# A change to a kernel

A Trainium2 kernel in raw Bass. Each change is traced through the code before it is run; then its result is given, and at the end why.

## The inputs

From the reference program:

~~~python
D_MODEL = 1024
BATCH = 1
SEQ = 256
DEPTH = 2
DEC_BATCH = 8
DEC_SEQ = 1
PAST_LEN = 2048
PAGE_SIZE = 128
N_EVEN = (DEPTH + 1) // 2
N_ODD = DEPTH // 2
GLA_HEADS = 4
GLA_DV = D_MODEL // 2 // GLA_HEADS
GLA_DK = GLA_DV // 2
GLA_KW = GLA_HEADS * GLA_DK
GLA_VW = GLA_HEADS * GLA_DV
GLA_GATE_RANK = 16
GLA_TAU = 16.0
GLA_CHUNK = 16
CONV_CH = D_MODEL // 2
CONV_WIDTH = 31
IN0_SIZES = (GLA_KW, GLA_KW, GLA_VW, GLA_VW, GLA_GATE_RANK, 2 * CONV_CH)
IN0_WIDTH = sum(IN0_SIZES)
MIX0_WIDTH = GLA_VW + CONV_CH
POOL_WINDOWS = (2, 4, 8, 16)
POOL_GROUPS = len(POOL_WINDOWS)
POOL_GC = D_MODEL // POOL_GROUPS
POOL_BUF = max(POOL_WINDOWS) - 1
MOE_GROUPS = 4
MOE_EXPERTS = 4
MOE_TOPK = 2
MOE_FF = 512
ALPHA = (2 * DEPTH) ** 0.25
BETA = (8 * DEPTH) ** -0.25
LN_EPS = 1e-5
kernel_name = "hybrid_gla_conformer_pool_hmoe_step"
~~~

The reference program's inputs, by name, type and shape:

~~~text
x_prompt: float32 [1, 256, 1024]
x_sample: float32 [8, 1, 1024]
state_gla: float32 [1, 8, 4, 64, 128]
state_conv: float32 [1, 8, 30, 512]
state_pool: float32 [1, 8, 15, 1024]
c_prompt: float32 [1, 1024]
c_sample: float32 [8, 1024]
w_ada: float32 [2, 2, 1024, 3072]
b_ada: float32 [2, 2, 3072]
ln_g: float32 [2, 2, 1024]
ln_b: float32 [2, 2, 1024]
w_in_even: float32 [1, 1024, 2576]
w_a2: float32 [1, 16, 256]
b_a: float32 [1, 256]
gla_norm_g: float32 [1, 512]
conv_w: float32 [1, 31, 512]
conv_b: float32 [1, 512]
conv_ln_g: float32 [1, 512]
conv_ln_b: float32 [1, 512]
w_out_even: float32 [1, 1024, 1024]
w_grp_pool: float32 [1, 4, 256, 256]
pool_scale: float32 [1, 1024]
w_out_odd: float32 [1, 1024, 1024]
w_coarse: float32 [2, 1024, 4]
b_coarse: float32 [2, 4]
w_fine: float32 [2, 4, 1024, 4]
b_fine: float32 [2, 4, 4]
w_gate: float32 [2, 4, 4, 1024, 512]
w_up: float32 [2, 4, 4, 1024, 512]
w_down: float32 [2, 4, 4, 512, 1024]
~~~

## The kernel

This version passes the check below. Parts that the changes do not touch are left out, as marked.

~~~python
from contextlib import ExitStack
import numpy as np
import concourse.bass as bass
from concourse import mybir
F32 = mybir.dt.float32
I32 = mybir.dt.int32
BF16 = mybir.dt.bfloat16
ALU = mybir.AluOpType
ACT = mybir.ActivationFunctionType
AX_X = mybir.AxisListType.X
P = 128
D = 1024
KD = D // P
SEQ = 256
NS = 8
T = SEQ + NS
TT = 3
HEADS, DK, DV = 4, 64, 128
TAPS = 31
HIST = TAPS - 1
CC = 4
PBUF = 15
WINDOWS = (2, 4, 8, 16)
EXPERTS = 16
FF = 512
KF = FF // P
C = 32
MAXCH = EXPERTS + (2 * T) // C + 1
STEPS = (T + C - 1) // C
ALPHA = (2 * 2) ** 0.25
EPS = 1e-5
TAU = 16.0
LEVELS = 7
RAMP = 16
NONE = 8192.0
FAR = 1e30
ADA_UNITS, ADA_FRONT = 6, 4
PIECES = [(0, 0, 4), (0, 4, 6), (1, 0, 4), (1, 4, 6), (2, 0, 3), (2, 3, 4), (2, 4, 6), (3, 0, 4), (3, 4, 6)]
V_LNG, V_LNB, V_BA, V_GN, V_CB, V_CLG, V_CLB, V_PS, V_CW = 96, 128, 160, 162, 166, 170, 174, 178, 186
V_ALL = V_CW + TAPS * CC
K_ID, K_ONE, K_TRI = 0, 128, 256
K_MASK = 384
K_TOKENS = K_MASK + LEVELS * 128
K_SLOT = K_TOKENS + SEQ + 4 * NS
K_BASE = K_SLOT + C
K_NCH = K_BASE + MAXCH + 2
K_TOK = K_NCH + STEPS
K_RCNT = K_TOK + TT
K_SELB = K_RCNT + 4 * RAMP
K_SELP = K_SELB + NS * DK
K_SELC = K_SELP + 4 * NS
K_VALID = K_SELC + 2 * NS
K_DESC = K_VALID + TT
K_HEAD = K_DESC + 4
K_NONE = K_HEAD + 7
K_ALL = K_NONE + TT
NSLOT = 9
RING = 6
LATE0 = 3200
SETS = [[(4, 5, 0), (6, 7, 8), (1, 2, 3)], [(6, 7, 8), (0, 1, 2), (3, 4, 5)]]
# ... lines 61 to 73 left out
PLAN = load_plan()
SLOT = dict(PLAN)
SET_FILLS = [[1, 1], [2 + EXPERTS // 3, 1 + EXPERTS // 3]]
FILL = {n: [s for m, s in PLAN[:i + 1] if len(m) == 2].count(SLOT[n]) for i, (n, _) in enumerate(PLAN)}
ORDER = [n for n, _ in PLAN]
def last_held(name):
    return [n for n in ORDER[:ORDER.index(name)] if SLOT[n] == SLOT[name]][-1:]
# ... lines 81 to 117 left out
    def __init__(self, eng, sem):
        self.eng, self.sem, self.value, self.done = eng, sem, {}, []
    def __call__(self, ins, signal=None):
        s = self.sem if signal is None else signal
        ins.then_inc(s, 1)
        self.value[s.name] = self.value.get(s.name, 0) + 1
        self.done.append((s, self.value[s.name]))
        return ins
    def sync(self, back=0):
        if len(self.done) > back:
            self.eng.wait_ge(*self.done[-1 - back])
def build(nc, I, O):
    with ExitStack() as ctx:
        def sb(name, shape, dt=F32):
            return ctx.enter_context(nc.sbuf_tensor(name, shape, dt))
        def sem(name):
            return ctx.enter_context(nc.semaphore(name))
# ... lines 135 to 139 left out
        htm = sb("htm", [P, TT, D])
# ... lines 141 to 155 left out
        used = [0]
        def part(cols, restart=None):
            if restart is not None:
                used[0] = restart
            a = used[0]
            used[0] += cols
            assert used[0] <= 9152, used[0]
            return work[:, a:a + cols]
# ... lines 164 to 174 left out
        qt = af[:, 0:4 * SEQ].rearrange("p (a t) -> p a t", a=2)
        kt = htm[:, 2, :].rearrange("p (a t) -> p a t", a=2)
        att = t2f[:, 0:HEADS * 3 * P].rearrange("p (h b t) -> p h b t", h=HEADS, b=3)
        kltm = t2f[:, HEADS * (SEQ + P):HEADS * (SEQ + 2 * P)].rearrange("p (a n) -> p a n", a=4)
        vtm = af[:, 0:2 * FF].rearrange("p (a n) -> p a n", a=2)
        vstm = af[:, 2 * FF:3 * FF]
        cs = af[:, 0:2 * D].rearrange("p (a n) -> p a n", a=2)
        conv_prod = part(2 * FF).rearrange("p (a n) -> p a n", a=2)
        wrep = part(FF)
        alr = stat[:, :]
        asmp = part(2 * NS).rearrange("p (a t) -> p a t", a=2)
# ... lines 186 to 188 left out
        TAPPED = len(tapped)
        SHARED = [(c, j) for c in (1, 3) for j in range(TAPS)] + [(2, j) for j in range(TAPS - 4, TAPS)]
        NSHARED = len(SHARED)
# ... lines 192 to 195 left out
        walr = t2f[:, 1536 + SEQ:1536 + SEQ + KD * 16].rearrange("p (k n) -> p k n", k=KD)
        state = htm[:, 0:2, :].rearrange("p a (b n) -> p (a b) n", n=2 * DV)
        PW = 16 + SEQ
        pa = part(KD * PW, 0).rearrange("p (k t) -> p k t", k=KD)
        pb = part(KD * PW).rearrange("p (k t) -> p k t", k=KD)
        wgrp = part(4 * 2 * SEQ).rearrange("p (g c n) -> p g c n", g=4, c=2)
        pbuf = part(D)
        psmp = part(KD * NS).rearrange("p (k b) -> p k b", k=KD)
        prow = htm[:, 2, :]
        silu = part(P, 0)
        hid = part(P)
        hidt = part(P)
        ysb = part(2 * P)
        sct = part(SEQ + 4 * NS)
        smp = part(P)
        gath = part(2 * P)
        hgc = part(2 * P)
        both = part(2 * TT * C).rearrange("p (i t c) -> p i t c", i=2, t=TT)
        pk = part(TT * C).rearrange("p (t c) -> p t c", t=TT)
        NCH = MAXCH + 1
        hot_r = t1f[:, 0:2 * TT * C].rearrange("p (i t c) -> p i t c", i=2, t=TT)
        hot_b = t1f[:, 256:256 + 2 * TT * NCH].rearrange("p (i t c) -> p i t c", i=2, t=TT)
        hot_c = t1f[:, 512:512 + 4 * TT * NCH].rearrange("p (i t b c) -> p i t b c", i=2, t=TT, b=2)
        past = t1f[:, 1024:1024 + 2 * TT * (NCH + 1)].rearrange("p (i t c) -> p i t c", i=2, t=TT)
        over = t1f[:, 1280:1280 + EXPERTS * STEPS].rearrange("p (e j) -> p e j", j=STEPS)
# ... lines 221 to 239 left out
        assert used[0] <= LATE0
        outb = htm
        tab = [sb(f"chunk_table{l}", [P, EXPERTS + 1], I32) for l in range(2)]
        bounds = [sb(f"expert_bounds{l}", [P, 6], I32) for l in range(2)]
        onef = sb("onef", [P, EXPERTS])
        epsb = sb("epsb", [P, 1])
        rowsA = t2f[:, 0:3 * P].rearrange("p (a n) -> p a n", a=3)
        ident = con[:, K_ID:K_ID + P]
        ones = con[:, K_ONE:K_ONE + P]
        tri = con[:, K_TRI:K_TRI + P]
        tokens = con[:, K_TOKENS:K_TOKENS + SEQ + 4 * NS]
        banks = ctx.enter_context(nc.psum_tensor("bank", [P, 8, 512], F32))
        bank = [banks[:, i, :] for i in range(8)]
        ASIDE = (12, 13, 14, 22, 23)
        def ada_bank(i):
            if i in ASIDE:
                return bank[7][:, 2 * P:]
            return bank[7 if i < 2 * ADA_UNITS else 3]
        def ada_rows_bank(i):
            return bank[6 if i <= 2 * ADA_UNITS or i == 22 else 2]
        fold = cT[:, 9 * KD:9 * KD + 18].rearrange("p (h w) -> p h w", h=2)
        GFIN, ROUTE = bank[0][:, 0:2 * DV], bank[6][:, 256:512]
        RANKS = bank[0][:, 0:64]
        POOLED = bank[6][:, 0:KD * NS]
        LN_SUM, LN_VAR = [bank[i][:, 0:T] for i in (4, 0, 0, 0)], [bank[i][:, 0:T] for i in (5, 1, 1, 1)]
        GU, HT, TABS = bank[0][:, 0:2 * P], bank[0][:, 2 * P:3 * P], bank[0][:, 3 * P:4 * P]
        GATH, Y, TURN = bank[1][:, 0:2 * P], bank[1][:, 2 * P:4 * P], bank[7][:, 0:2 * P]
        SUM = [bank[2 + i // 2][:, SEQ * (i % 2):SEQ * (i % 2 + 1)] for i in range(KD)]
        SAMPLES, SAMPLES_T = bank[6][:, 0:DK], bank[6][:, P:2 * P]
        MEAN_PART, VAR_PART = ([bank[i][:, 0:T] for i in n] for n in ((5, 0, 1, 0), (0, 4, 4, 4)))
        LOGITS, LOGITS_S = [bank[i][0:20, 0:SEQ] for i in (0, 4)], [bank[i][0:20, 0:NS] for i in (1, 5)]
        ACT_TILES = 6
        GROUPS = (3, 0, 1, 2)
        GROUP_TILES = [2 * g + c for g in GROUPS for c in range(2)]
        s_con, s_rows, s_x, s_c, s_small, s_state, s_hist = map(sem, (
            "constants_in", "vectors_in", "x_in", "c_in", "small_in", "state_in", "history_in"))
# ... lines 276 to 280 left out
        FINAL_AFFINE = {n: I[n].rearrange("l s d -> (l s) d")[3:4, :] for n in ("ln_g", "ln_b")}
        XT = [banks[:, 0:2, :], banks[:, 2:4, :], banks[0:NS, 6:8, :]]
# ... lines 283 to 292 left out
        def E(name):
            if name not in ev:
                ev[name] = sem(name)
            return ev[name]
        def unit_free(eng, name):
            for n in last_held(name):
                if n[0] == "ada":
                    eng.wait_ge(E("ada_units"), n[1] + 1)
                elif n[0] == "in":
                    eng.wait_ge(E("z_done"), Z_TILES.index((n[1], 3)) + 1)
                else:
                    eng.wait_ge(E(n[0] + "_done"), 4 * (n[1] + 1))
        def unit_ready(pe, name):
            pe.wait_ge(unit_in[SLOT[name]], 16 * FILL[name])
        def held(s):
            return ring[:, s, :] if s < RING else late[:, s - RING, :]
        def slot(name, m):
            return held(SLOT[name]).rearrange("p (k n) -> p k n", k=m)
        def bcast(ap, shape):
            return ap.broadcast_to(shape)
        w_in = I["w_in_even"][0]
        zcols = {"q": 0, "k": 256, "v": 512, "g": 1024, "alr": 1536, "ua": 1552, "ug": 2064}
        def ksplit(ap):
            return ap.rearrange("(k p) n -> p k n", p=P)
        def ada_slice(i):
            s, n = divmod(i, ADA_UNITS)
            return ksplit(I["w_ada"][s // 2, s % 2][:, FF * n:FF * (n + 1)])
        def unit_source(name):
            kind, n = name
            if kind == "ada":
                return ada_slice(n)
            if kind == "in":
                a = zcols["q" if n == "qk" else n]
                return ksplit(w_in[:, a:a + FF])
            return ksplit(I["w_out_even" if kind == "out0" else "w_out_odd"][0][:, FF * n:FF * (n + 1)])
        ONCE = {n: sem(n) for n in ("table_ready", "bounds_ready", "hots_ready", "tabs_done", "tabs_copied", "zeroed",
                                 "samples_copied", "samples_turned")}
        M = [{**ONCE, **{n: sem(f"{n}{l}") for n in (
            "pick_half", "picked", "gathered", "gath_copied", "turned", "chunk_ready", "gu_done", "silu_done",
            "hid_done", "ht_done", "ht_copied", "down_done", "y_copied", "scat_ready", "scattered")}} for l in range(2)]
        LN_BASE = [0, KD, 2 * KD + 1, 3 * KD + 1]
        VEC_ROWS = []
        for col, t, r0, name in ((0, 0, 0, "b_ada"), (V_LNG, 1, 0, "ln_g"), (V_LNB, 1, 32, "ln_b"),
                                 (V_BA, 1, 64, "b_a"), (V_GN, 1, 66, "gla_norm_g"), (V_CB, 1, 70, "conv_b"),
                                 (V_CLG, 1, 74, "conv_ln_g"), (V_CLB, 1, 78, "conv_ln_b"),
                                 (V_PS, 1, 82, "pool_scale"), (V_CW, 2, 0, "conv_w")):
            a = I[name]
            lead = " ".join("abc"[:len(a.shape) - 1])
            VEC_ROWS.append((col, r0, t, a.rearrange(f"{lead} (n p) -> ({lead} n) p", p=P)))
        N_ROWS, N_SMALL, N_ROUTE, N_HIST = len(VEC_ROWS), 2, 14, 2
        def ln_gain(idx, k):
            return vec[:, V_LNG + KD * idx + k:V_LNG + KD * idx + k + 1]
        def ln_bias(idx, k):
            return vec[:, V_LNB + KD * idx + k:V_LNB + KD * idx + k + 1]
        Z_UNITS = ("qk", "ug", "ua", "v", "g")
        Z_TILES = ([("alr", 0), ("qk", 0), ("la", 0), ("la", 1)] + [("qk", n) for n in range(1, 4)]
                   + [(nm, n) for n in range(4) for nm in ("ug", "ua")] + [(nm, n) for nm in ("v", "g") for n in range(4)])
        Z_BANK = [0, 1, 2, 3, 4, 5, 0] + [4 + i % 2 for i in range(16)]
        Z_BY = ["d" if nm in ("la", "ua") else "a" for nm, _ in Z_TILES]
        Z_COUNT = {w: Z_BY.count(w) for w in "ad"}
        def h_ready(eng, idx, k):
            if k < ACT_TILES:
                eng.wait_ge(E("ln_h"), ACT_TILES * idx + k + 1)
            else:
                eng.wait_ge(E("ln_h_last"), (KD - ACT_TILES) * idx + k - ACT_TILES + 1)
        def z_free(eng, i):
            eng.wait_ge(E("z_copied_" + Z_BY[i]), Z_BY[:i + 1].count(Z_BY[i]))
        def tap(j, c):
            return vec[:, V_CW + j * CC + c:V_CW + j * CC + c + 1]
        ATTENTION = ("v_tr0", "v_tr1", "vs_tr", "hist_done", "o_done", "kl_tr", "conv_rows_tr", "gfin_done", "os_done")
        def attended(name):
            return E("attention_step"), ATTENTION.index(name) + 1
        block = ctx.enter_context(nc.Block())
        @block.sync
        def _(sp):
# ... lines 368 to 370 left out
            def fill(name):
                sp.dma_start(slot(name, KD), unit_source(name)).then_inc(unit_in[SLOT[name]], 16)
            def expert_unit(l, i, e1):
                name = ("w_gate", "w_up", "w_down")[i]
                w = I[name][l].rearrange("g e d f -> (g e) d f")[e1]
                if not isinstance(e1, int):
                    w = w.rearrange("a d f -> (a d) f")
                return w.rearrange("(k p) n -> p k n" if i == 2 else "(p k) n -> p k n", p=P)
            def fill_expert(l, e, i, e1=None):
                name = (l, e, i)
                sp.dma_start(slot(name, KD if i < 2 else KF), expert_unit(l, i, e if e1 is None else e1))\
                    .then_inc((gu_in if i < 2 else down_in)[e % 3], 16)
            def fill_rest(l):
                sp.wait_ge(M[l]["table_ready"], l + 1)
                with sp.Fori(1, EXPERTS // 3) as ep:
                    for j in range(3):
                        e = sp.snap(3 * ep + j)
                        chunks = sp.value_load(tab[l][0:1, bass.ds(e - 2, 1)], min_val=1, max_val=MAXCH)
                        for i in range(3):
                            sp.wait_ge(M[l]["gu_done" if i < 2 else "down_done"], chunks)
                            fill_expert(l, j, i, bass.ds(e, 1))
                chunks = sp.value_load(tab[l][0:1, EXPERTS - 3:EXPERTS - 2], min_val=1, max_val=MAXCH)
                for i in range(3):
                    sp.wait_ge(M[l]["gu_done" if i < 2 else "down_done"], chunks)
                    fill_expert(l, EXPERTS - 1, i)
            for name in ORDER[:ORDER.index(("ada", 12)) + 1]:
# ... lines 397 to 421 left out
            for i in range(3):
                sp.wait_ge(M[0]["gu_done" if i < 2 else "down_done"], chunks14)
                fill(("ada", 15 + i))
            chunks15 = sp.value_load(tab[0][0:1, EXPERTS:EXPERTS + 1], min_val=1, max_val=MAXCH)
            sp.wait_ge(M[0]["gu_done"], chunks15)
            for i in range(2):
                fill(("out1", i))
            sp.wait_ge(M[0]["down_done"], chunks15)
            fill(("ada", 18))
            for i in range(19, 22):
# ... lines 432 to 453 left out
            chunks13 = sp.value_load(tab[1][0:1, EXPERTS - 2:EXPERTS - 1], min_val=1, max_val=MAXCH)
            sp.wait_ge(M[1]["gu_done"], chunks13)
            for i, n in enumerate(("ln_g", "ln_b")):
                sp.dma_start(final_rows[:, i, :], FINAL_AFFINE[n].broadcast_to([P, D])).then_inc(s_final, 16)
# ... lines 458 to 465 left out
        def _(pe):
# ... lines 467 to 497 left out
            def column_sums(name, src, dst):
                n = len(src)
                for i in range(n):
                    last = mm(dst, ones, src[i], start=(i == 0), stop=(i == n - 1))
                last.then_inc(E(name), 1)
            def partial_sums(dst, src, tiles, first):
                for q, m in enumerate(tiles):
                    last = mm(dst[C * q:C * (q + 1), :], ones[:, 0:C], src[:, m, :], start=first is not False, stop=not first,
                              tile_position=(0, C * q))
                return last
            def spread_sum(n, dst, name):
                pe.wait_ge(E("ln_part_copied"), n)
                mm(dst, ones, ln_part[:, :], start=True, stop=True).then_inc(E(name), 1)
            def layer_norm_sum(idx, half):
                pe.wait_ge(E("ln_r"), LN_BASE[idx] + 4 * half + 4)
                last = partial_sums(MEAN_PART[idx], t1, range(4 * half, 4 * half + 4), not half)
                if half:
                    last.then_inc(E("ln_part_done"), 1)
            def layer_norm_sum_x(idx):
                for half in range(2):
                    pe.wait_ge(E("ln_r"), LN_BASE[idx] + 4 * half + 5)
                    last = partial_sums(MEAN_PART[idx], x, range(4 * half, 4 * half + 4), not half)
                last.then_inc(E("ln_part_done"), 1)
            def layer_norm_mean(idx):
                spread_sum(2 * idx + 1, LN_SUM[idx], "ln_sum")
            def layer_norm_var(idx):
                for half in range(2):
                    pe.wait_ge(E("ln_sq"), 4 * idx + 2 * half + 2)
                    last = partial_sums(VAR_PART[idx], t2, range(4 * half, 4 * half + 4), not half)
                last.then_inc(E("ln_part_done"), 1)
            def layer_norm_spread(idx):
                spread_sum(2 * idx + 2, LN_VAR[idx], "ln_var")
            def token_major(use, src):
                for t in range(TT):
                    n = min(P, T - t * P)
                    for hf in range(2):
                        b = bank[2 * t + hf]
                        for m in range(4):
                            last = tr(b[0:n, P * m:P * (m + 1)], src[:, 4 * hf + m, t * P:t * P + n], ident)
                        last.then_inc(E("tm_tr"), 1)
            def token_major_out():
                def turn_x(t, k):
                    n = min(P, T - t * P)
                    return tr(XT[t][:, k // 4, P * (k % 4):P * (k % 4 + 1)], x[:, k, t * P:t * P + n], ident)
                for hf in range(2):
                    for k in range(4 * hf, 4 * hf + 4):
# ... lines 544 to 554 left out
            def routing(l):
# ... lines 556 to 565 left out
                for t in range(TT):
                    last = tr(ROUTE[:, 20 * t:20 * t + 20], lgt[:, P * t:P * (t + 1)], ident[0:20, 0:20])
                last.then_inc(E("route_logits"), 1)
            def ranks(l):
                pe.wait_ge(E("route_mask"), l + 1)
                pe.wait_ge(E("tm_a"), 2 * TT * l + 1)
                flat = mask4.rearrange("p t n -> p (t n)")
                mm(RANKS, tri, flat, start=True, stop=False)
                for t in range(1, TT + 1):
                    last = mm(RANKS[:, EXPERTS * t:], ones, flat[:, 0:EXPERTS * (TT + 1 - t)], start=False, stop=(t == TT))
                last.then_inc(E("route_ranks"), 1)
            def moe(l):
                m = M[l]
                def gather(n):
                    pe.wait_ge(m["picked"], n)
                    for t in range(TT):
                        for q in range(4):
                            last = mm(GATH[C * q:C * (q + 1), :], pk[:, t, :], htm[:, t, 2 * P * q:2 * P * (q + 1)],
                                      start=(t == 0), stop=(t == TT - 1), tile_position=(0, C * q))
                    last.then_inc(m["gathered"], 1)
                def turn(n):
                    pe.wait_ge(m["gath_copied"], n)
                    for b in range(2):
                        last = tr(TURN[:, P * b:P * (b + 1)], gath[:, P * b:P * (b + 1)], ident)
                    last.then_inc(m["turned"], 1)
                def tables():
                    pe.wait_ge(m["hots_ready"], l + 1)
                    for n in range(2 * TT):
                        i, t = divmod(n, TT)
                        for q in range(4):
                            last = mm(TABS[C * q:C * (q + 1), 0:2 * NCH], hot_r[:, i, t, :],
                                      hot_c[:, i, t].rearrange("p b c -> p (b c)"), start=(n == 0),
                                      stop=(n == 2 * TT - 1), tile_position=(0, C * q))
                    last.then_inc(m["tabs_done"], 1)
                def gate_up(wgu, ks):
                    for k in ks:
                        for q in range(4):
                            c0 = FF * k + P * q
                            last = mm(GU[C * q:C * (q + 1), :].rearrange("p (a n) -> p a n", a=2),
                                      hgc[:, P * (k % 2) + C * (k // 2):P * (k % 2) + C * (k // 2 + 1)],
                                      wgu[:, :, c0:c0 + P], start=(k == 0), stop=(k == KD - 1),
                                      tile_position=(0, C * q))
                    return last
                def down(wd):
                    for q in range(4):
                        for dq in range(4):
                            last = mm(Y[C * dq:C * (dq + 1), :], hidt[:, C * q:C * (q + 1)],
                                      wd[:, q, 2 * P * dq:2 * P * (dq + 1)], start=(q == 0), stop=(q == 3),
                                      tile_position=(0, C * dq))
                    last.then_inc(m["down_done"], 1)
                def clear_sums(*which):
                    nothing, finite = ysb.bitcast(BF16), con[:, 0:2 * P].bitcast(BF16)
                    for b in which:
                        n = 2 * NS * 4 if b == 6 else 2 * SEQ
                        mm(bank[b][:, 0:n], nothing[:, 0:P], finite[:, 0:n], start=True, stop=False)
                def rows_ready(n):
                    pe.wait_ge(m["scat_ready"], n)
                    pe.wait_ge(m["y_copied"], n)
                def sample_sums(final=False):
                    for q in range(4):
                        last = mm(SAMPLES[C * q:C * (q + 1), :], sct[:, SEQ:], ysb[:, DK * q:DK * (q + 1)], start=False, stop=final,
                                  tile_position=(0, C * q))
                    return last
                def scatter(final=False):
                    for b in range(2):
                        for dq in range(4):
                            r = slice(C * dq, C * (dq + 1))
                            last = mm(SUM[2 * dq + b], ysb[r, P * b:P * (b + 1)], sct[r, 0:SEQ], start=False, stop=final and b == 1,
                                      tile_position=(C * dq, 0))
                    return last
                pe.wait_ge(E("tm_a"), 2 * TT * (l + 1))
                pe.wait_ge(m["zeroed"], l + 1)
                clear_sums(2, 4, 5)
                gather(1)
                tables()
                pe.wait_ge(E("ada_copied"), (5, 9)[l])
                turn(1)
                clear_sums(6, 3)
                pe.wait_ge(m["tabs_copied"], l + 1)
                for n in ("y_copied", "scat_ready"):
                    pe.sem_inc(m[n], 1)
                pe.wait_ge(m["table_ready"], l + 1)
                pe.wait_ge(m["bounds_ready"], l + 1)
                def expert(j, lo, hi, both_filled, filled):
                    s = SETS[l][j]
                    wgu, wd = (ring, late)[s[0] >= RING][:, s[0] % RING:s[0] % RING + 2], slot((l, j, 2), KF)
                    with pe.Fori(lo, hi) as g:
                        g1, g2 = pe.snap(g + 1), pe.snap(g + 2)
                        pe.wait_ge(m["chunk_ready"], g1)
                        pe.wait_ge(gu_in[j], both_filled)
                        gate_up(wgu, range(KD)).then_inc(m["gu_done"], 1)
                        rows_ready(g1)
                        gather(g2)
                        scatter()
                        pe.wait_ge(m["hid_done"], g1)
                        tr(HT, hid, ident).then_inc(m["ht_done"], 1)
                        turn(g2)
                        sample_sums().then_inc(m["scattered"], 1)
                        pe.wait_ge(m["ht_copied"], g1)
                        pe.wait_ge(down_in[j], filled)
                        down(wd)
                def bounds_of(group, n):
                    word = pe.value_load(bounds[l][0:1, group], min_val=0, max_val=2 ** 24 - 1)
                    return [pe.snap(((word >> (6 * i)) & 63).with_bounds(min_val=0, max_val=MAXCH)) for i in range(n + 1)]
                with pe.Fori(0, EXPERTS // 3) as ep:
                    both_filled, filled = ([pe.snap(n * (ep + SET_FILLS[l][j])) for j in range(2)] for n in (32, 16))
                    b = bounds_of(bass.ds(ep, 1), 3)
                    for j in range(3):
# ... lines 674 to 676 left out
                total = pe.value_load(tab[l][0:1, EXPERTS:EXPERTS + 1], min_val=EXPERTS, max_val=MAXCH)
                g1 = pe.snap(total + 1)
                rows_ready(g1)
                sample_sums(True)
                scatter(True).then_inc(m["scattered"], 1)
                pe.wait_ge(m["chunk_ready"], g1)
                pe.wait_ge(m["samples_copied"], l + 1)
                tr(SAMPLES_T, smp, ident).then_inc(m["samples_turned"], 1)
            pe.wait_ge(s_con, 16)
            pe.wait_ge(E("silu_c"), 1)
            for k in range(KD):
                last = tr(bank[5][:, 9 * k:9 * k + 9], cs[0:9, 0, P * k:P * (k + 1)], ident[0:9, 0:9])
            last.then_inc(E("opening_tr"), 1)
            ada_unit(0)
            pe.wait_ge(s_rows, 16 * N_ROWS)
            for i, n in enumerate((96, 90, 124)):
                o = (0, 96, 186)[i]
                last = tr(bank[4][:, o:o + n], rowsA[0:n, i, :], ident[0:n, 0:n])
            last.then_inc(E("opening_tr"), 1)
            pe.wait_ge(s_x, 32)
            for k in range(KD):
                if k >= 4:
                    pe.wait_ge(E("x_copied"), k - 3)
                for t in range(TT):
                    n = min(P, T - t * P)
                    last = tr(bank[k % 4][:, t * P:t * P + n], htm[0:n, t, P * k:P * (k + 1)], ident[0:n, 0:n])
                last.then_inc(E("opening_tr"), 1)
            for i in range(1, ADA_FRONT):
# ... lines 705 to 768 left out
            def spread_v(i):
                if i >= 2:
                    pe.wait_ge(E("vb_taken"), i - 1)
                for bb in range(2):
                    b = 2 * i + bb
                    for r in range(2):
                        last = mm(bank[2 + i % 2][DK * r:DK * (r + 1), SEQ * bb:SEQ * (bb + 1)].rearrange(
                                      "p (a n) -> p a n", a=2),
                                  con[0:NS, K_SELB + DK * b:K_SELB + DK * (b + 1)], vs4[:, r], start=True, stop=True)
                last.then_inc(E("vb_done"), 1)
# ... lines 779 to 930 left out
        def _(act):
            fn = nc.scalar.activation
            A = Steps(act, act_n)
            def copy(dst, src, signal=None, scale=1.0):
                return A(fn(dst, src, ACT.Copy, scale=scale), signal)
            def ada_unit(i):
                act.wait_ge(E("ada_units"), i + 1)
                if i >= 2:
                    act.wait_ge(E("ada_tr"), i - 1)
                copy(ada_rows[:, i % 2, :], ada_rows_bank(i)[:, 0:2 * P], E("ada_rows_copied"))
            act.dma_start(htm[:, 0:2, :], I["x_prompt"][0].rearrange("(t p) d -> p t d", p=P)).then_inc(s_x, 16)
            act.wait_ge(s_c, 32)
            A(fn(cs[0:9, 1, :], cs[0:9, 0, :], ACT.Sigmoid), E("c_sig"))
            act.wait_ge(E("htm_zeroed"), 1)
            act.dma_start(htm[0:NS, 2, :], I["x_sample"][:, 0, :]).then_inc(s_x, 16)
            for _, r, c, src in VEC_ROWS:
                act.dma_start(rowsA[r:r + src.shape[0], c, :], src).then_inc(s_rows, 16)
# ... lines 948 to 971 left out
            def level_exp(s):
                act.wait_ge(E("level_diff"), s)
                A(fn(dE[:, 2 * SEQ * (s % 2):2 * SEQ * (s % 2 + 1)], dE[:, 2 * SEQ * (s % 2):2 * SEQ * (s % 2 + 1)],
                     ACT.Exp), E("level_exp"))
# ... lines 976 to 1036 left out
            def warm_up(func):
                i = next(warmed)
                A(fn(warm[:, i:i + 1], epsb[:, :], func))
# ... lines 1040 to 1061 left out
            def layer_norm(idx, units=()):
                s = idx + 1
                act.wait_ge(E("ln_part_done"), 2 * idx + 1)
                copy(ln_part[:, :], MEAN_PART[idx], E("ln_part_copied"))
                for p in range(4):
                    act.wait_ge(E("ln_c"), 4 * idx + p + 1)
# ... lines 1068 to 1070 left out
                act.wait_ge(E("ln_part_done"), 2 * idx + 2)
                copy(ln_part[:, :], VAR_PART[idx], E("ln_part_copied"))
                act.wait_ge(E("ln_var"), idx + 1)
                A(fn(stat[:, :], LN_VAR[idx], ACT.Sqrt, scale=1.0 / (C * D), bias=epsb[:, 0:1]), E("ln_std"))
# ... lines 1075 to 1089 left out
            def token_major(use, dst, t):
                n = min(P, T - t * P)
                for hf in range(2):
                    act.wait_ge(E("tm_tr"), 6 * use + 2 * t + hf + 1)
                    copy(dst[0:n, t, :].rearrange("p (k m i) -> p m k i", k=KD, m=KD)[:, 4 * hf:4 * (hf + 1)],
                         bank[2 * t + hf][0:n, :].rearrange("p (m i k) -> p m k i", m=4, k=KD), E("tm_a"))
            def routing_logits(l):
                act.wait_ge(E("logits_zeroed"), l + 1)
                act.wait_ge(E("route_logits"), 3 * l + 2)
                A(fn(lgt[:, 0:SEQ], LOGITS[l], ACT.Identity, bias=br[:, l:l + 1]), E("route_lg"))
            def routing_exp(l, i):
                act.wait_ge(E("route_d"), 2 * l + i)
                A(fn(small[5 * i - 4], small[5 * i - 5], ACT.Exp), E("route_e"))
            def moe(l):
                m = M[l]
                act.wait_ge(m["gathered"], 1)
                copy(gath, GATH, m["gath_copied"])
                act.wait_ge(m["turned"], 1)
                copy(hgc, TURN, m["chunk_ready"])
                act.wait_ge(m["table_ready"], l + 1)
                total = act.value_load(tab[l][0:1, EXPERTS:EXPERTS + 1], min_val=EXPERTS, max_val=MAXCH)
                with act.Fori(0, total) as g:
                    g1, g2 = act.snap(g + 1), act.snap(g + 2)
                    act.wait_ge(m["gu_done"], g1)
                    fn(silu, GU[:, 0:P], ACT.Silu).then_inc(m["silu_done"], 1)
                    act.wait_ge(m["gathered"], g2)
                    fn(gath, GATH, ACT.Copy).then_inc(m["gath_copied"], 1)
                    act.wait_ge(m["ht_done"], g1)
                    fn(hidt, HT, ACT.Copy).then_inc(m["ht_copied"], 1)
                    act.wait_ge(m["turned"], g2)
                    fn(hgc, TURN, ACT.Copy).then_inc(m["chunk_ready"], 1)
                    act.wait_ge(m["down_done"], g1)
                    act.wait_ge(m["scattered"], g1)
                    fn(ysb, Y, ACT.Copy).then_inc(m["y_copied"], 1)
            def route(l, units):
                routing_logits(l)
                token_major(l, htm, 0)
                routing_exp(l, 1)
                token_major(l, htm, 1)
                routing_exp(l, 2)
                if l:
                    act.wait_ge(E("mix0_stored"), 2)
                token_major(l, htm, 2)
                for i in units:
                    ada_unit(i)
# ... lines 1135 to 1142 left out
            for i in range(2):
                copy(prow[0:PBUF + NS, 512 * i:512 * (i + 1)], bank[i][0:PBUF + NS, :], E("prow_copied"))
            for i, m in enumerate(GROUP_TILES):
                act.wait_ge(E("grp_done"), i + 1)
# ... lines 1147 to 1161 left out
        def _(dve):
            v = nc.vector
            S = Steps(dve, dve_n)
            def tt(out, a, b, op, signal=None):
                return S(v.tensor_tensor(out, a, b, op), signal)
            def ts(out, a, s1, s2, op0, op1, signal=None):
                return S(v.tensor_scalar(out, a, s1, s2, op0, op1), signal)
            def stt(out, a, s, b, op0, op1, signal=None):
                return S(v.scalar_tensor_tensor(out=out, in0=a, scalar=s, in1=b, op0=op0, op1=op1), signal)
            def one_op(out, a, s1, op, signal=None):
                return S(v.tensor_scalar(out, a, s1, None, op), signal)
# ... lines 1173 to 1204 left out
            def fold_norm(s):
                g, b = (ln_scaled[:, i, KD * (s - 1):KD * s].unsqueeze(2).broadcast_to([P, KD, 9]) for i in range(2))
                shift, scale, spare = (ada[:, s, KD * i:KD * (i + 1), :] for i in range(3))
                S.sync()
                tt(spare, scale, b, ALU.mult)
                tt(scale, scale, g, ALU.mult)
                S.sync()
                tt(shift, shift, spare, ALU.add, E("modulation"))
            def modulate0():
                S.sync()
                tt(h[:, :, SEQ:T], x[:, :, SEQ:T], ada[:, 0, KD:2 * KD, 1:9], ALU.mult)
                S.sync()
                tt(h[:, :, SEQ:T], h[:, :, SEQ:T], ada[:, 0, 0:KD, 1:9], ALU.add)
                for k in range(KD):
                    ts(h[:, k, 0:SEQ], x[:, k, 0:SEQ], ada[:, 0, KD + k, 0:1], ada[:, 0, k, 0:1], ALU.mult, ALU.add,
                       E("h0_ready"))
            def projected(name, s, b0):
                S.sync()
                for m in range(KD):
                    dve.wait_ge(E(name + "_done"), m + 1)
                    src = bank[b0 + m % 4][:, 0:T]
                    tt(stat[:, NS * m:NS * (m + 1)], src[:, SEQ:T], ada[:, s, 2 * KD + m, 1:9], ALU.mult)
                    stt(t1[:, m, 0:SEQ], src[:, 0:SEQ], ada[:, s, 2 * KD + m, 0:1], x[:, m, 0:SEQ], ALU.mult, ALU.add,
                        E(name + "_taken"))
                    S.sync(1)
                    tt(t1[:, m, SEQ:T], stat[:, NS * m:NS * (m + 1)], x[:, m, SEQ:T], ALU.add, E("ln_r"))
            def clear_chunk(l):
                S(v.memset(lgt[:, T:], 0.0), E("logits_zeroed"))
                S(v.memset(mask4[:, TT, :], 0.0))
                S(v.memset(ysb, 0.0))
                S(v.memset(sct, 0.0), M[l]["zeroed"])
# ... lines 1236 to 1240 left out
                def modulation():
                    ada_copy(idx + 1, 3 if idx == 1 else 0)
                    fold_norm(idx + 1)
# ... lines 1244 to 1286 left out
            def gated(n):
                i = Z_TILES.index(("ua", n))
                dve.wait_ge(E("z_done"), i + 1)
                dve.wait_ge(E("z_copied_a"), Z_BY[:i].count("a"))
                tt(glu[:, n, HIST:HIST + T], bank[Z_BANK[i]][:, 0:T], sg[:, n, :], ALU.mult, E("z_copied_d"))
            def level_diff(s):
                b2 = 2 ** (s - 1)
                S.sync()
                view = lambda ap: ap.rearrange("p (m s j) -> p m s j", s=2, j=b2)
                bb, dd = view(bcum), view(dE[:, 2 * SEQ * (s % 2):2 * SEQ * (s % 2 + 1)])
                m = SEQ // b2
                ref = bb[:, :, 0, b2 - 1:b2].broadcast_to([P, m, b2])
                tt(dd[:, :, 1, :], bb[:, :, 1, :], ref, ALU.subtract)
                tt(dd[:, :, 0, :], ref, bb[:, :, 0, :], ALU.subtract, E("level_diff"))
            def level_qk(s):
                dve.wait_ge(E("level_exp"), s)
                if s >= 3:
                    dve.wait_ge(E("level_done"), s - 1)
                ex = dE[:, 2 * SEQ * (s % 2):2 * SEQ * (s % 2 + 1)].rearrange("p (a t) -> p a t", a=2)
                c = slice(SEQ * (s % 2), SEQ * (s % 2 + 1))
                tt(qt[:, :, c], q_[:, :, 0:SEQ], ex, ALU.mult)
                tt(kt[:, :, c], k_[:, :, 0:SEQ], ex, ALU.mult, E("level_qk"))
# ... lines 1309 to 1330 left out
            def taps(i0, i1):
                for c, j in tap_order[i0:i1]:
                    if j == 0:
                        ts(t1[:, 4 + c, 0:SEQ], glu[:, c, 0:SEQ], tap(0, c), vec[:, V_CB + c:V_CB + c + 1],
                           ALU.mult, ALU.add)
                    else:
                        dve.wait_ge(*newest[c])
                        stt(t1[:, 4 + c, 0:SEQ], glu[:, c, j:j + SEQ], tap(j, c), t1[:, 4 + c, 0:SEQ], ALU.mult, ALU.add,
                            None)
                    newest[c] = S.done[-1]
# ... lines 1341 to 1361 left out
            def state_update(i):
                dve.wait_ge(E("vb_done"), i + 1)
                b = bank[2 + i % 2]
                for a in range(2):
                    pv = b.rearrange("p (b a n) -> p b a n", b=2, a=2)[:, :, a, :]
                    tt(pv, pv, k_[:, a, SEQ + 2 * i:SEQ + 2 * i + 2].unsqueeze(2).broadcast_to([P, 2, DV]), ALU.mult)
                S.sync()
                tt(state[:, 2 * i:2 * i + 2, :], state[:, 2 * i:2 * i + 2, :],
                   b.rearrange("p (b n) -> p b n", b=2), ALU.add, E("state_new") if i == 3 else E("vb_taken"))
# ... lines 1371 to 1451 left out
            def first_of(out, eq, top):
                S.sync()
                tt(eq, eq, con[:, K_DESC:K_DESC + 4].unsqueeze(1).broadcast_to([P, TT, 4]), ALU.mult)
                S.sync()
                S(v.tensor_reduce(top, eq, AX_X, ALU.max))
                S.sync()
                tt(out, eq, top.broadcast_to([P, TT, 4]), ALU.is_equal)
# ... lines 1459 to 1567 left out
                stt(packed[:, 1], tabf[:, 2:18:3], 4096.0, packed[:, 0], ALU.mult, ALU.add)
                S.sync()
                stt(packed[:, 0], tabf[:, 3:19:3], 262144.0, packed[:, 1], ALU.mult, ALU.add)
                S.sync()
                S(v.tensor_copy(bounds[l][:, :], packed[:, 0]), M[l]["bounds_ready"])
            def moe(l):
                m = M[l]
                s = 2 * l + 1
                gate = ada[:, s, 2 * KD:, :]
                dve.wait_ge(m["tabs_done"], l + 1)
                S(v.tensor_copy(tabs, TABS[:, 0:2 * NCH]), m["tabs_copied"])
                dve.wait_ge(m["tabs_copied"], l + 1)
                total = dve.value_load(tab[l][0:1, EXPERTS:EXPERTS + 1], min_val=EXPERTS, max_val=MAXCH)
                with dve.Fori(0, total) as g:
                    g1 = dve.snap(g + 1)
                    dve.wait_ge(m["silu_done"], g1)
                    v.scalar_tensor_tensor(out=hid, in0=silu, scalar=tabs[:, bass.ds(NCH + g, 1)], in1=GU[:, P:2 * P],
                                           op0=ALU.mult, op1=ALU.mult).then_inc(m["hid_done"], 1)
                    dve.wait_ge(m["scattered"], g1)
                    v.tensor_scalar(sct, tokens, tabs[:, bass.ds(g, 1)], None, ALU.is_equal)\
                        .then_inc(m["scat_ready"], 1)
                dve.wait_ge(m["scattered"], dve.snap(total + 1))
                raw = stat[:, 0:NS * KD].rearrange("p (k b) -> p k b", k=KD)
                S(v.tensor_copy(smp.rearrange("p (i n) -> p i n", i=2), SAMPLES.unsqueeze(1).broadcast_to([P, 2, DK])),
                  m["samples_copied"])
                for i in range(KD):
                    if i == 4:
                        dve.wait_ge(m["samples_turned"], l + 1)
                        for hf in range(2):
                            r = slice(DK * hf, DK * (hf + 1))
                            view = lambda ap: ap.rearrange("p (q r) b -> p r q b", r=2)
                            tt(view(raw[r]), SAMPLES_T[r].rearrange("p (r h q b) -> p h r q b", r=2, h=2, q=4)[:, hf],
                               view(gate[r, :, 1:9]), ALU.mult)
                        S.sync()
                        tt(x[:, :, SEQ:T], x[:, :, SEQ:T], raw, ALU.add, E("ln_r"))
                    stt(x[:, i, 0:SEQ], SUM[i], gate[:, i, 0:1], x[:, i, 0:SEQ], ALU.mult, ALU.add, E("ln_r"))
# ... lines 1604 to 1637 left out
        def _(pool):
            v = nc.gpsimd
            B = Steps(pool, pool_n)
            def store(dst, src):
                stores[0] += 1
                pool.dma_start(dst, src).then_inc(s_out, 16)
# ... lines 1644 to 1697 left out
            def moe(l):
                m = M[l]
                all_r = hot_r.rearrange("p i t c -> p (i t) c")
                all_b = hot_b.rearrange("p i t c -> p (i t) c")
                flat = both.rearrange("p i t c -> p (i t) c")
                def picks(g, g1):
                    v.tensor_tensor(flat, all_r, all_b[:, :, bass.ds(g, 1)].broadcast_to([P, 2 * TT, C]), ALU.mult)\
                        .then_inc(m["pick_half"], 1)
                    pool.wait_ge(m["pick_half"], g1)
                    v.tensor_tensor(pk, both[:, 0], both[:, 1], ALU.add).then_inc(m["picked"], 1)
                pool.wait_ge(E("picks_ready"), l + 1)
                picks(0, 1)
                pool.wait_ge(m["table_ready"], l + 1)
                total = pool.value_load(tab[l][0:1, EXPERTS:EXPERTS + 1], min_val=EXPERTS, max_val=MAXCH)
                with pool.Fori(1, pool.snap(total + 1)) as g:
                    pool.wait_ge(m["gathered"], pool.snap(g))
                    picks(g, pool.snap(g + 1))
            moe(0)
# ... lines 1716 to 1726 left out
_INS = ["x_prompt", "x_sample", "state_gla", "state_conv", "state_pool", "c_prompt", "c_sample", "w_ada", "b_ada",
# ... lines 1728 to 1730 left out
_OUTS = [(1, SEQ, D), (NS, 1, D), (1, 1, HEADS, DK, DV), (1, 1, HIST, FF), (1, 1, PBUF, D),
         (1, NS, HEADS, DK, DV), (1, NS, HIST, FF), (1, NS, PBUF, D)]
def kernel(**inputs):
# ... lines 1734 to 1740 left out
    for name, a in arrays.items():
        ins[name[3:]] = nc.dram_tensor(name, a.shape, mybir.dt.from_np(a.dtype), kind="ExternalInput").ap()
    outs = [nc.dram_tensor(f"out_{i}", s, F32, kind="ExternalOutput").ap() for i, s in enumerate(_OUTS)]
# ... lines 1744 to 1747 left out
~~~

## The check

Each version is built for the chip and then run in the instruction-level simulator with its race detector on. The run must end, and the outputs must be finite and agree with the reference within bounds. A version can fail by a data race, a semaphore race, a deadlock, NaN or inf, wrong values, a read of memory that it has not written, or a refusal by the build. The simulator fills memory that was never written with NaN and refuses most reads of bytes that still belong to an earlier tile.

## Change 1, to the kernel above

~~~diff
--- before.py
+++ after.py
@@ -208,7 +208,6 @@
         ysb = part(2 * P)
         sct = part(SEQ + 4 * NS)
         smp = part(P)
-        gath = part(2 * P)
         hgc = part(2 * P)
         both = part(2 * TT * C).rearrange("p (i t c) -> p i t c", i=2, t=TT)
         pk = part(TT * C).rearrange("p (t c) -> p t c", t=TT)
@@ -262,8 +261,8 @@
         RANKS = bank[0][:, 0:64]
         POOLED = bank[6][:, 0:KD * NS]
         LN_SUM, LN_VAR = [bank[i][:, 0:T] for i in (4, 0, 0, 0)], [bank[i][:, 0:T] for i in (5, 1, 1, 1)]
-        GU, HT, TABS = bank[0][:, 0:2 * P], bank[0][:, 2 * P:3 * P], bank[0][:, 3 * P:4 * P]
-        GATH, Y, TURN = bank[1][:, 0:2 * P], bank[1][:, 2 * P:4 * P], bank[7][:, 0:2 * P]
+        GU, TABS = bank[0][:, 0:2 * P], bank[0][:, 3 * P:4 * P]
+        GATH, Y = bank[1][:, 0:2 * P], bank[1][:, 2 * P:4 * P]
         SUM = [bank[2 + i // 2][:, SEQ * (i % 2):SEQ * (i % 2 + 1)] for i in range(KD)]
         SAMPLES, SAMPLES_T = bank[6][:, 0:DK], bank[6][:, P:2 * P]
         MEAN_PART, VAR_PART = ([bank[i][:, 0:T] for i in n] for n in ((5, 0, 1, 0), (0, 4, 4, 4)))
@@ -328,8 +327,7 @@
         ONCE = {n: sem(n) for n in ("table_ready", "bounds_ready", "hots_ready", "tabs_done", "tabs_copied", "zeroed",
                                  "samples_copied", "samples_turned")}
         M = [{**ONCE, **{n: sem(f"{n}{l}") for n in (
-            "pick_half", "picked", "gathered", "gath_copied", "turned", "chunk_ready", "gu_done", "silu_done",
-            "hid_done", "ht_done", "ht_copied", "down_done", "y_copied", "scat_ready", "scattered")}} for l in range(2)]
+            "pick_half", "picked", "gathered", "chunk_ready", "gu_done", "silu_done", "hid_done", "hid_turned", "down_done", "y_copied", "scat_ready", "scattered")}} for l in range(2)]
         LN_BASE = [0, KD, 2 * KD + 1, 3 * KD + 1]
         VEC_ROWS = []
         for col, t, r0, name in ((0, 0, 0, "b_ada"), (V_LNG, 1, 0, "ln_g"), (V_LNB, 1, 32, "ln_b"),
@@ -580,14 +578,10 @@
                     pe.wait_ge(m["picked"], n)
                     for t in range(TT):
                         for q in range(4):
-                            last = mm(GATH[C * q:C * (q + 1), :], pk[:, t, :], htm[:, t, 2 * P * q:2 * P * (q + 1)],
+                            last = mm(GATH[C * q:C * (q + 1), :].rearrange("p (k i) -> p k i", k=KD), pk[:, t, :],
+                                      htm[:, t, :].rearrange("p (k q i) -> p q k i", k=KD, q=4)[:, q],
                                       start=(t == 0), stop=(t == TT - 1), tile_position=(0, C * q))
                     last.then_inc(m["gathered"], 1)
-                def turn(n):
-                    pe.wait_ge(m["gath_copied"], n)
-                    for b in range(2):
-                        last = tr(TURN[:, P * b:P * (b + 1)], gath[:, P * b:P * (b + 1)], ident)
-                    last.then_inc(m["turned"], 1)
                 def tables():
                     pe.wait_ge(m["hots_ready"], l + 1)
                     for n in range(2 * TT):
@@ -600,10 +594,9 @@
                 def gate_up(wgu, ks):
                     for k in ks:
                         for q in range(4):
-                            c0 = FF * k + P * q
-                            last = mm(GU[C * q:C * (q + 1), :].rearrange("p (a n) -> p a n", a=2),
-                                      hgc[:, P * (k % 2) + C * (k // 2):P * (k % 2) + C * (k // 2 + 1)],
-                                      wgu[:, :, c0:c0 + P], start=(k == 0), stop=(k == KD - 1),
+                            cols = wgu[:, :, FF * k:FF * (k + 1)].rearrange("p a (j q i) -> p q a j i", j=KF, q=4)[:, q]
+                            last = mm(GU[C * q:C * (q + 1), :].rearrange("p (a j i) -> p a j i", a=2, j=KF),
+                                      hgc[:, C * k:C * (k + 1)], cols, start=(k == 0), stop=(k == KD - 1),
                                       tile_position=(0, C * q))
                     return last
                 def down(wd):
@@ -639,7 +632,6 @@
                 gather(1)
                 tables()
                 pe.wait_ge(E("ada_copied"), (5, 9)[l])
-                turn(1)
                 clear_sums(6, 3)
                 pe.wait_ge(m["tabs_copied"], l + 1)
                 for n in ("y_copied", "scat_ready"):
@@ -657,11 +649,8 @@
                         rows_ready(g1)
                         gather(g2)
                         scatter()
-                        pe.wait_ge(m["hid_done"], g1)
-                        tr(HT, hid, ident).then_inc(m["ht_done"], 1)
-                        turn(g2)
                         sample_sums().then_inc(m["scattered"], 1)
-                        pe.wait_ge(m["ht_copied"], g1)
+                        pe.wait_ge(m["hid_turned"], g1)
                         pe.wait_ge(down_in[j], filled)
                         down(wd)
                 def bounds_of(group, n):
@@ -1102,22 +1091,12 @@
                 A(fn(small[5 * i - 4], small[5 * i - 5], ACT.Exp), E("route_e"))
             def moe(l):
                 m = M[l]
-                act.wait_ge(m["gathered"], 1)
-                copy(gath, GATH, m["gath_copied"])
-                act.wait_ge(m["turned"], 1)
-                copy(hgc, TURN, m["chunk_ready"])
                 act.wait_ge(m["table_ready"], l + 1)
                 total = act.value_load(tab[l][0:1, EXPERTS:EXPERTS + 1], min_val=EXPERTS, max_val=MAXCH)
                 with act.Fori(0, total) as g:
-                    g1, g2 = act.snap(g + 1), act.snap(g + 2)
+                    g1 = act.snap(g + 1)
                     act.wait_ge(m["gu_done"], g1)
                     fn(silu, GU[:, 0:P], ACT.Silu).then_inc(m["silu_done"], 1)
-                    act.wait_ge(m["gathered"], g2)
-                    fn(gath, GATH, ACT.Copy).then_inc(m["gath_copied"], 1)
-                    act.wait_ge(m["ht_done"], g1)
-                    fn(hidt, HT, ACT.Copy).then_inc(m["ht_copied"], 1)
-                    act.wait_ge(m["turned"], g2)
-                    fn(hgc, TURN, ACT.Copy).then_inc(m["chunk_ready"], 1)
                     act.wait_ge(m["down_done"], g1)
                     act.wait_ge(m["scattered"], g1)
                     fn(ysb, Y, ACT.Copy).then_inc(m["y_copied"], 1)
@@ -1574,15 +1553,21 @@
                 m = M[l]
                 s = 2 * l + 1
                 gate = ada[:, s, 2 * KD:, :]
+                dve.wait_ge(m["gathered"], 1)
+                S(v.transpose(hgc, GATH), m["chunk_ready"])
                 dve.wait_ge(m["tabs_done"], l + 1)
                 S(v.tensor_copy(tabs, TABS[:, 0:2 * NCH]), m["tabs_copied"])
                 dve.wait_ge(m["tabs_copied"], l + 1)
                 total = dve.value_load(tab[l][0:1, EXPERTS:EXPERTS + 1], min_val=EXPERTS, max_val=MAXCH)
                 with dve.Fori(0, total) as g:
-                    g1 = dve.snap(g + 1)
+                    g1, g2 = dve.snap(g + 1), dve.snap(g + 2)
                     dve.wait_ge(m["silu_done"], g1)
                     v.scalar_tensor_tensor(out=hid, in0=silu, scalar=tabs[:, bass.ds(NCH + g, 1)], in1=GU[:, P:2 * P],
                                            op0=ALU.mult, op1=ALU.mult).then_inc(m["hid_done"], 1)
+                    dve.wait_ge(m["hid_done"], g1)
+                    v.transpose(hidt, hid).then_inc(m["hid_turned"], 1)
+                    dve.wait_ge(m["gathered"], g2)
+                    v.transpose(hgc, GATH).then_inc(m["chunk_ready"], 1)
                     dve.wait_ge(m["scattered"], g1)
                     v.tensor_scalar(sct, tokens, tabs[:, bass.ds(g, 1)], None, ALU.is_equal)\
                         .then_inc(m["scat_ready"], 1)
~~~

### Trace

1. Hunks in order.
 - `gath = part(2 * P)` goes; `hgc`, `both`, `pk` and later parts move down 256 columns.
 - `HT` (bank 0) and `TURN` (bank 7) go; `GATH` and `Y` stay in bank 1.
 - `gath_copied`, `turned`, `ht_done`, `ht_copied` go; `hid_turned` comes.
 - `gather` writes `GATH` in a new column order; `turn` is removed.
 - `gate_up` takes strided weight columns and `hgc[:, C * k:C * (k + 1)]`.
 - PE drops `turn(1)`, the `hid` transpose and `turn(g2)`, and waits `hid_turned` before `down`.
 - ACT loses the `gath`, `hidt` and `hgc` copies.
 - DVE gains one `v.transpose(hgc, GATH)` in front of the loop, and `v.transpose(hidt, hid)` and `v.transpose(hgc, GATH)` inside it.

2. Is the gathered layout right? The Trainium skill says the VectorE transpose turns independent 32×32 blocks. `GATH[32q+c, 32k+i]` takes `htm` position 128k+32q+i. After the block transpose, `hgc[32q+i, 32k+c]` holds that value, so `hgc[p, 32k+c]` is position 128k+p. `token_major` stores feature 128m+8i+k at position 128k+16m+i, so position 128k+p is feature 8p+k. The weights use `"(p k) n -> p k n"`, row 8p+k. They agree.

3. Does the hidden layout agree? `"p a (j q i) -> p q a j i"` with j=4, q=4, i=32 puts FF column 128j+32q+i at `GU[32q+c, 128a+32j+i]`. `hid` is [128,128], with the gate and the product in the same order. Blocks turned: `hidt[32q+i, 32j+c]` is FF row 128j+p. `down` pairs `hidt[:, C*q:...]` with `wd[:, q, ...]`, loaded as `"(k p) n -> p k n"`, row 128q+p. That is correct for q=0 and q=3 alike. The routing scalar is `tabs[:, NCH+g]`, per partition; partition 32q+c still belongs to chunk slot c, and every partition of a chunk shares the table column.

4. Operand legality. The weight operand has partitions and [2,4,32], 256 columns; `GATH` gets [8,32], also 256 columns; both outputs fit one 2 KiB bank. VectorE may read PSUM, and each transpose has one input only. Both dims are multiples of 32. The Trainium skill does not say that fp32 is barred from this transpose. The `mm` wrapper is left out.

5. Do the counters meet? `chunk_ready`: the preamble gives 1, DVE trip g gives g+2. PE trip 0 waits 1, trip 5 waits 6, and the closing wait is `total + 1`, reached by the last trip. `hid_turned`: trip g raises it to g+1, and PE waits g1=g+1. `gathered`: `gather(1)` gives 1, trip g gives g+2, and DVE waits g2. In trip 0, `gather(2)` needs `y_copied` and `scat_ready` at 1, both given by `pe.sem_inc`, and `picked` at 2, given by the pool after `gathered` 1. DVE's wait for `gathered` 2 comes before its `scat_ready` increment, but PE's trip 0 does not need that increment. The ACT loop waits on `gu_done`, then on `down_done` and `scattered`. No cycle appears.

6. Are the SBUF reuses ordered? `hidt` is rewritten in trip g after `silu_done` g+1; ACT issues that silu after waiting `down_done` g, so the last `down` has read it. `hgc` is rewritten after `gathered` g2, which PE raises behind `gate_up` of the same trip; the matmuls complete in order. `silu` is rewritten by ACT after `down_done`, which follows `hid_turned`, which follows DVE's read. `hid` read on DVE follows `dve.wait_ge(m["hid_done"], g1)`, the semaphore VectorE needs for a same-engine read after write. In front of the loop, `gathered` 1 puts DVE behind `picked` and the `tm_a` waits before `hgc` is first written. All closed on the printed lines.

7. Bank 0 and its removed waits. `GU` is read by ACT, then by DVE after `silu_done`; PE next writes bank 0 in the next trip's `gate_up`, after it waited `hid_turned`, which DVE raises after the `GU` read. `TABS` is copied before `tabs_copied`, waited by PE. Closed.

8. Bank 1 and its removed waits. `GATH, Y = bank[1][:, 0:2 * P], bank[1][:, 2 * P:4 * P]`: both lie in one bank over all four quadrants. In the passing code PE's `turn(g2)` waited `gath_copied` g2 before `down(wd)`, so the read of `GATH` had ended before `Y` was written. That wait goes with `turn`. What stands in its place?
 PE trip 0: `gather(g2)` raises `gathered` to 2, `scatter`, `sample_sums`, `pe.wait_ge(m["hid_turned"], g1)`, the `down_in` wait, then `down` writes `Y` in bank 1.
 DVE trip 0: `hid`, `v.transpose(hidt, hid).then_inc(m["hid_turned"], 1)`, the wait for `gathered` 2, then `v.transpose(hgc, GATH)` reads bank 1.
 `hid_turned` is raised in front of the `GATH` read, so it does not cover it. `chunk_ready` covers it, but PE waits for that only at the head of the next trip, after `down`. `down_in` is a weight-load semaphore and says nothing of DVE.

9. Can it overlap in time? `hid_turned` releases `down` at the moment DVE goes to the `GATH` transpose, whose `gathered` was raised earlier in PE's queue, before the scatter. So PE's sixteen `down` matmuls run beside a 256-column DVE read, in the same bank and quadrants. A middle trip is alike, as is the last, where `gather(total+1)` is still issued. The Trainium skill's PSUM page says that a TensorE write against a VectorE read in one bank × quadrant raises `PSUM_COLLISION` even on disjoint columns.

10. A second pair in the same bank: ACT's `fn(ysb, Y, ACT.Copy)` waits `down_done` and `scattered`, neither raised after the `GATH` transpose, so ACT's read of bank 1 is also unordered with DVE's read. The first pair comes earlier.

11. Remaining places. Bank 7 loses `TURN`, which only frees it. The moved `part` columns shrink the total, so `assert used[0] <= LATE0` still holds. A use of `gath` or `HT` in a left-out line cannot be judged.

12. Weighing. The arithmetic, the counts and the SBUF orders hold. The fault found is the bank 1 overlap of `down` with `v.transpose(hgc, GATH)`, reached in the first trip of the first expert loop. The forecast is a race report, as a PSUM bank conflict; the doubt left is whether the detector judges by bank or only by bytes, since the bytes are disjoint.

Verdict before the run: it fails with a data race (chance of passing: 23 in 100).

### Result

The version failed with a data race.

~~~text
PsumBankConflict: PSUM bank conflict (core 0): PE WRITE(bank) and the earlier DVE READ(bank) both use PSUM bank 1, partitions 0-31, and nothing orders them: the earlier instruction is DVE instruction #301 and engine PE is only synchronized with DVE instructions through #300.
Prior Instruction I-3965 : DVE StreamTranspose wait:S[gathered0]>=R[DVE_tmp_3962] out=[dt.float32@big_set+1056:[[15616, 128], [1, 256]]] in=[dt.float32@bank_set+512:[[4096, 128], [1, 256]]]  update:S[chunk_ready0]++1
Current Instruction I-1500 :  PE Matmult wait:S[down_in0]>=R[PE_tmp_1497] out=[dt.float32@bank_set+768:[[4096, 32], [1, 256]]] in=[dt.float32@ring_set:[[24576, 128], [1, 256]], dt.float32@big_set+256:[[15616, 128], [1, 32]]] start_tensor_calc=True stop_tensor_calc=False tile_size=(128, 32) tile_position=(0, 0) 
~~~

## Trying a fix

Step 8 found it: I-3965 reads `GATH` (bank+512) and raises `chunk_ready0`; I-1500 is `down` writing `Y` (bank+768), and DVE #300 is the `hidt` transpose. Before `down`, PE needs `chunk_ready` at `g2`; that also orders step 10's ACT read, without relying on left-out bank 7 uses.

~~~diff
--- before.py
+++ after.py
@@ -652,4 +652,5 @@
                         sample_sums().then_inc(m["scattered"], 1)
                         pe.wait_ge(m["hid_turned"], g1)
+                        pe.wait_ge(m["chunk_ready"], g2)
                         pe.wait_ge(down_in[j], filled)
                         down(wd)
~~~

The preamble raises `chunk_ready` to 1 and trip g raises it to g+2, which is `g2`. DVE's transpose needs only `gathered` at `g2`, issued earlier by PE, so no cycle forms. ACT reads `Y` behind `down_done`, hence behind the transpose too. No space changes. The doubt left is a second fault hidden by the first: wrong values from the block layouts, or a conflict through the moved work columns in left-out lines. Chance of passing: 80 in 100.

The patched version passed the check.

The run confirms that the added wait closes both the reported pair and step 10's, and no hidden fault showed; it was not run on a chip. The patch cures the fault and keeps the whole change. It gives up the overlap of `down(wd)` with the `GATH` transpose. Moving `GATH` or `Y` to the columns freed by `TURN` would be another place to mend, subject to bank 7's uses in left-out lines.

## Why change 1 failed

Two engines may not use one PSUM bank and quadrant at once, so their accesses must be ordered; the Trainium skill's PSUM page says so, even for disjoint columns. Before the change, `turn(g2)` waited for `gath_copied` in front of `down(wd)`. The change left `hid_turned` as the only wait on VectorE in that place, and the transpose that raises it stands in front of the one that reads `GATH`. On a chip (not run), an actual overlap of the TensorE write with the VectorE read would raise `PSUM_COLLISION` and can return wrong data.

The trace in hindsight. Step 8 decided it, and step 9 added the bank-and-quadrant rule; both hold. The result settles step 12's doubt, "whether the detector judges by bank or only by bytes": by bank. Step 10's second pair was not reported; it stands in the failing code, and the patched version orders it, because `down_done` now follows PE's wait for the `GATH` transpose. Step 4 left the `mm` wrapper and the fp32 transpose open; the float32 StreamTranspose was built and reached, and the patched version passes with it.

To carry over. When a change removes a copy and its wait and hands the PSUM read to another engine, list every tensor that shares a PSUM bank and quadrant with it. Check that each read or write of them by another engine is ordered either before that read starts or after it has ended. For an access that comes after, a wait on the read itself or on something ordered after it will do; a wait on the instruction in front of the read will not.
